# A change to a kernel

A Trainium2 kernel in raw Bass. Each change is traced through the code before it is run; then its result is given, and at the end why.

## The inputs

From the reference program:

~~~python
D_MODEL = 1024
BATCH = 1
SEQ = 1024
DEPTH = 1
DEC_BATCH = 8
DEC_SEQ = 8
PAST_LEN = 1024
PAGE_SIZE = 128
SB_HEADS = 8
SB_HEAD_DIM = 64
SB_WIDTH = SB_HEADS * SB_HEAD_DIM
Q_BLOCK = 128
SB_BIAS_INIT = -6.0
SSM_INNER = D_MODEL
SSM_HEAD_DIM = 64
SSM_HEADS = SSM_INNER // SSM_HEAD_DIM
SSM_GROUPS = 2
SSM_STATE = 128
CONV_WIDTH = 4
SSM_CHUNK = 128
CONV_DIM = SSM_INNER + 2 * SSM_GROUPS * SSM_STATE
PEER_HEADS = 8
PEER_KEYS = 128
PEER_EXPERTS = PEER_KEYS * PEER_KEYS
PEER_KEY_DIM = 256
PEER_TOPK = 16
PEER_TOKEN_BLOCK = 128
EPS = 1e-6
IN_SPLIT_SIZES = (SB_WIDTH, SB_WIDTH, SB_WIDTH, SSM_INNER, CONV_DIM, SSM_HEADS, D_MODEL, D_MODEL)
IN_PROJ_COLS = 3 * SB_WIDTH + SSM_INNER + CONV_DIM + SSM_HEADS + 2 * D_MODEL
kernel_name = 'hybrid_stickbreak_ssd_peer_decode_step'
~~~

The reference program's inputs, by name, type and shape:

~~~text
x_prompt: float32 [1, 1024, 1024]
x_sample: float32 [8, 8, 1024]
cache_k: float32 [1, 80, 128, 8, 64]
cache_v: float32 [1, 80, 128, 8, 64]
state_conv: float32 [1, 8, 3, 1536]
state_ssm: float32 [1, 8, 16, 64, 128]
page_table: int32 [8, 8]
c_prompt: float32 [1, 1024]
c_sample: float32 [8, 1024]
norm1_w: float32 [1, 1024]
norm2_w: float32 [1, 1024]
w_ada: float32 [1, 1024, 6144]
b_ada: float32 [1, 6144]
w_in: float32 [1, 1024, 6160]
sb_bias: float32 [1, 8]
conv_w: float32 [1, 4, 1536]
conv_b: float32 [1, 1536]
dt_bias: float32 [1, 16]
a_log: float32 [1, 16]
d_skip: float32 [1, 16]
ssm_norm_w: float32 [1, 1024]
w_br_attn: float32 [1, 512, 1024]
w_br_ssm: float32 [1, 1024, 1024]
w_out: float32 [1, 1024, 1024]
peer_w_query: float32 [1, 1024, 2048]
peer_keys1: float32 [1, 128, 128]
peer_keys2: float32 [1, 128, 128]
peer_u: float32 [1, 16384, 1024]
peer_v: float32 [1, 16384, 1024]
norm_f_w: float32 [1024]
~~~

## The kernel

This version passes the check below. Parts that the changes do not touch are left out, as marked.

~~~python
from contextlib import ExitStack, contextmanager
import numpy as np
import concourse.bass as bass
from concourse import mybir
ALU = mybir.AluOpType
ACT = mybir.ActivationFunctionType
AX = mybir.AxisListType
F32 = mybir.dt.float32
F16 = mybir.dt.float16
I32 = mybir.dt.int32
U32 = mybir.dt.uint32
P = 128
D = 1024
KC = D // P
SEQ = 1024
NSEQ = 8
LS = 8
TS = NSEQ * LS
# ... lines 19 to 21 left out
HEADS, HD = 8, 64
AW = HEADS * HD
SH, SP_ = 16, 64
NG, NST = 2, 128
CW = 4
CONV = D + 2 * NG * NST
# ... lines 28 to 34 left out
EH, TOPK, NK = 8, 16, 128
GRP = 4
NGRP = NK // GRP
TB = 32
TD = (TILES - 1) * P - TS
NTB = TD // TB
DSPLITS = ((0, TD // 2), (TD // 2, TD // 2))
ND = len(DSPLITS)
FULL = EH * TOPK
BLOCKS = 2
NROWS = BLOCKS * FULL
# ... lines 46 to 60 left out
MOD_FIRST = 2 * KC
# ... lines 62 to 70 left out
    def __init__(self, eng, sem, passed=None):
        self.eng, self.sem, self.passed, self.base, self.n = eng, sem, passed, 0, 0
# ... lines 73 to 90 left out
def constants():
# ... lines 92 to 102 left out
    same = r // LS == q // LS
    c[:TS, C_BTRI:C_BTRI + TS] = same & (r <= q)
    c[:TS, C_BSTRICT:C_BSTRICT + TS] = same & (r < q)
    c[:TS, C_SEQ:C_SEQ + NSEQ] = r // LS == np.arange(NSEQ)[None, :]
    p = np.arange(P)
    c[:, C_PAIR:C_PAIR + TS] = p[:, None] % TS == np.arange(TS)[None, :]
    odd = p // LS % 2
    c[:, C_SIDE], c[:, C_SIDE + 1] = 1 - odd, odd
    return c
def build(nc, a):
    with ExitStack() as top:
        taken = []
        def sem(name):
            taken.append(nc.alloc_semaphore(name=name))
            return taken[-1]
        def keep(name, shape, dt=F32):
            return top.enter_context(nc.sbuf_tensor(name, shape, dt))
# ... lines 120 to 132 left out
        a["u_rows"] = nc.dram_tensor("tmp_u_rows", (NK, P, D), F32, kind="Internal").ap()
        with nc.sbuf_tensor("dt_tok", [P, TILES + 1, SH], F32) as s["dt_tok"]:
            with nc.sbuf_tensor("q", [HD, 2, SEQ], F32) as s["q"], nc.sbuf_tensor("k", [HD, 2, SEQ], F32) as s["k"], \
                    nc.sbuf_tensor("v_tok", [P, TILES + 1, AW], F32) as s["v_tok"]:
                with nc.sbuf_tensor("in_ring", [P, RING, KC, P], F32) as s["w_in"]:
                    s["w_in_loaded"] = [sem(f"w_in{u}") for u in range(RING)]
                    with nc.sbuf_tensor("x", [P, KC, T], F32) as s["x"]:
# ... lines 140 to 145 left out
            with nc.sbuf_tensor("y", [P, KC, T], F32) as s["y"]:
                ssd_phase(nc, a, s, sem)
                with nc.sbuf_tensor("x_again", [P, KC, T], F32) as s["x"]:
# ... lines 149 to 155 left out
        with nc.sbuf_tensor("u_chunks", [P, 4, KC, P], F32) as s["u"], \
                nc.sbuf_tensor("u_parts", [P, 2, 4, KC, P], F16) as s["u16"], \
                nc.sbuf_tensor("score_space", [P, 2 * 2 * EH * NK], F32) as s["scores"], \
                nc.sbuf_tensor("onehot_space", [P, 7 * SUB * NK], F16) as s["onehots"], \
                nc.sbuf_tensor("cand_space", [P, 2, EH, NCAND], F32) as s["cands"]:
            s["first"] = first_group(s)
            with nc.sbuf_tensor("h_parts", [P, 2, KC, T], F16) as s["h16"], \
                    nc.sbuf_tensor("row_top", [P, BLOCKS, 2 * EH, TOPK], F32) as s["row_top"], \
                    nc.sbuf_tensor("row_top_i", [P, BLOCKS, 2 * EH, TOPK], U32) as s["row_top_i"]:
# ... lines 165 to 170 left out
def first_group(s):
    spare = s["cands"][:, :, :, :].rearrange("p c h n -> p (c h n)").bitcast(F16)
    n = GRP * TD
    def v_part(x, j):
        return spare[:, x * D:(x + 1) * D] if j == GRP - 1 else s["u16"][:, x, j, :, :].rearrange("p k e -> p (k e)")
# ... lines 176 to 180 left out
class Norm:
    def __init__(self, nc, sem, name, src, squares, s, psum, chunks=KC, rstd=None, splits=SPLITS):
# ... lines 183 to 197 left out
    def roots(self, act):
        for i, (t0, n) in enumerate(self.splits):
# ... lines 200 to 206 left out
        def add(k, i):
            t0, n = self.splits[i]
            return pe.matmul(self.psum[:, i, 0:n], ones, self.sq[:, k, t0:t0 + n], start=(k == 0),
                             stop=(k == self.chunks - 1))
# ... lines 211 to 219 left out
    def vector(self, dve):
        for i, (t0, n) in enumerate(self.splits):
# ... lines 222 to 225 left out
def modulated(dve, link, s, src, dst, norm_w, shift, scale, scaled, bound=None):
# ... lines 227 to 231 left out
    if bound is not None:
# ... lines 233 to 236 left out
        link.link(dve.tensor_scalar(bound[:, 0:1], bound[:, 0:1], D ** 0.5 * (1 + 2.0 ** -10), None, ALU.mult))
        link.link(dve.tensor_tensor(bound[:, 0:1], bound[:, 0:1], bound[:, 1:2], ALU.max))
        link.mark(dve.tensor_scalar(bound[:, 0:1], bound[:, 0:1], 2.0, None, ALU.mult))
    def per_seq(t):
        return t[:, :, 1:].unsqueeze(3).to_broadcast([P, KC, NSEQ, LS])
# ... lines 242 to 244 left out
    own = dst[:, :, SEQ:T].rearrange("p k (s l) -> p k s l", l=LS)
# ... lines 246 to 253 left out
    def __init__(self, nc, ctx, sem, name, tops, ring, spare=()):
        self.tops, self.ring = tops, ring
# ... lines 256 to 270 left out
    def vector(self, dve, turn, per, k, first=0):
# ... lines 272 to 276 left out
class Turned:
    FILLS = 2
    def __init__(self, nc, ctx, sem, name, a, s, sweep, banks):
        self.a, self.s, self.sweep, self.banks = a, s, sweep, banks
        self.rows = ctx.enter_context(nc.sbuf_tensor(name + "_rows", [P, 2, D], F32))
# ... lines 282 to 288 left out
        at = k * self.FILLS + fill
# ... lines 290 to 298 left out
    def scalar(self, act, turn, per, k, fill, first=0):
        at, slot = k * self.FILLS + fill, k % 2
        if fill == 0:
            act.wait_ge(self.stored[slot], turn * (16 * per // 2) + 16 * (k // 2 + 1))
        act.wait_ge(self.turned, turn * (per * self.FILLS) + at + 1)
        act.copy(self.rows[:, slot, fill * 512:(fill + 1) * 512],
                 self.banks[at % len(self.banks)]).then_inc(self.taken, 1)
        if fill == self.FILLS - 1:
# ... lines 307 to 310 left out
            act.dma_start(to, self.rows[:, slot, :]).then_inc(self.stored[slot], 16)
# ... lines 312 to 318 left out
class Scales:
    ROWS, N = 32, 3
# ... lines 321 to 358 left out
def product(pe, bank, left, right, first, last):
    for x, parts in ((0, (0, 1)), (1, (0,))):
        for q, (t0, n) in enumerate(SPLITS):
# ... lines 362 to 369 left out
def ada_phase(nc, a, s, sem):
    N = 1 + NSEQ
    GROUP = 4
    GROUPS = MOD_FIRST // GROUP
    with ExitStack() as ctx:
        ring = ctx.enter_context(nc.sbuf_tensor("ada_ring", [P, MOD_FIRST, KC, P], F32))
        cond = ctx.enter_context(nc.sbuf_tensor("cond", [P, KC, N], F32))
        rows = ctx.enter_context(nc.sbuf_tensor("mod_rows", [N, MOD_FIRST, P], F32))
# ... lines 378 to 389 left out
        with nc.Block() as block:
# ... lines 391 to 412 left out
            def _(pe):
# ... lines 414 to 427 left out
                for c in range(MOD_FIRST):
                    mm = pe.transpose(turn_ps[:, c, :], rows[:, c, :], s["const"][0:N, C_ID:C_ID + N])
                mm.then_inc(mod_turned, 1)
            @block.vector
            def _(dve):
                def copy_rows(g):
                    dve.wait_ge(mod_summed, g + 1)
                    dve.tensor_copy(rows[:, g * GROUP:(g + 1) * GROUP, :].rearrange("q c m -> q (c m)"),
# ... lines 436 to 446 left out
def project_phase(nc, a, s, sem):
    TURNS = NCH // RING
    with ExitStack() as ctx:
        def sb(name, shape):
            return ctx.enter_context(nc.sbuf_tensor(name, shape, F32))
        ring, w_in = s["w_in"], s["w_in_loaded"]
# ... lines 453 to 461 left out
        raw_s = sb("raw_s", [P, NSEQ, CW - 1 + LS])
# ... lines 463 to 491 left out
        with nc.Block() as block:
# ... lines 493 to 502 left out
            def _(sp):
# ... lines 504 to 512 left out
                for u in range(2):
                    rows = slice(u * HD, (u + 1) * HD)
                    sp.dma_start(s["q"][:, u, :], a["proj"][0, rows, 0:SEQ]).then_inc(heads_in, 16)
                    sp.dma_start(s["k"][:, u, :], a["k_out"][0, rows, 0:SEQ]).then_inc(heads_in, 16)
# ... lines 517 to 572 left out
            def _(act):
# ... lines 574 to 589 left out
                def take(i, func, row0, dest, swept, last=False):
                    for u in range(RING):
# ... lines 592 to 601 left out
                        for j, (t0, n) in enumerate(SPLITS):
# ... lines 603 to 621 left out
                with act.Fori(CH_X // RING, CH_G // RING) as i:
                    act.wait_ge(unit_ready, i + 1)
                    for u in range(RING):
                        b = u % 2
                        for j, (t0, n) in enumerate(SPLITS):
# ... lines 627 to 630 left out
                            if own < n:
                                ins = act.activation(raw_s[:, :, CW - 1:], ps[:, b * NS + j, own:n].rearrange(
                                    "p (s l) -> p s l", l=LS), ACT.Copy, scale=unit[:, :])
# ... lines 634 to 652 left out
            def _(dve):
# ... lines 654 to 679 left out
                def convolve(c):
# ... lines 681 to 683 left out
                    cs = conv[:, SEQ:T].rearrange("p (s l) -> p s l", l=LS)
# ... lines 685 to 687 left out
                    at_s = link.mark(dve.tensor_scalar(cs, raw_s[:, :, 0:LS], tap(0), bias,
                                                       ALU.mult, ALU.add))
                    for j in range(1, CW):
# ... lines 691 to 695 left out
                        ins = dve.scalar_tensor_tensor(cs, raw_s[:, :, j:j + LS], tap(j), cs,
# ... lines 697 to 700 left out
                    dve.tensor_copy(out[:, 1:, :], raw_s[:, :, LS:LS + CW - 1]).then_inc(convolved, 1)
# ... lines 702 to 771 left out
def attend_phase(nc, a, s, sem):
    with ExitStack() as ctx:
        def sb(name, shape):
            return ctx.enter_context(nc.sbuf_tensor(name, shape, F32))
# ... lines 776 to 789 left out
        ROWS = 2 * LS
# ... lines 791 to 847 left out
        V_LOAD_AT = {step: k for k, step in enumerate((*range(1, 9), *range(13, 21)))}
        V_SWEEP_AT = {step: k for k, step in enumerate((*range(3, 11), *range(16, 24)))}
# ... lines 850 to 856 left out
        with nc.Block() as block:
            @block.sync
            def _(sp):
# ... lines 860 to 867 left out
                def load(h, u):
                    row = h * HD if isinstance(h, int) else bass.ds(h * HD, HD)
                    rows = slice(row, row + HD) if isinstance(h, int) else row
                    sp.dma_start(q[:, u, :], q_rows[rows, 0:SEQ]).then_inc(qk_in[u], 16)
                    sp.dma_start(k[:, u, :], k_rows[rows, 0:SEQ]).then_inc(qk_in[u], 16)
# ... lines 873 to 929 left out
            def _(pe):
# ... lines 931 to 940 left out
                def past_scores(i, qs):
# ... lines 942 to 946 left out
                    for q in qs:
# ... lines 948 to 953 left out
                        rows = qz[:, i, q * P:(q + 1) * P]
                        keys = kp[:, q, :, :].rearrange("p j k -> p (j k)")
                        for b in range(2):
                            mm = pe.matmul(zp[:, b * 512:(b + 1) * 512], rows, keys[:, b * 512:(b + 1) * 512],
# ... lines 958 to 1065 left out
            def _(dve):
# ... lines 1067 to 1073 left out
                def blocks():
# ... lines 1075 to 1085 left out
                    for g in range(2):
                        rows = slice(g * HD, (g + 1) * HD)
                        for c in range(NC_):
                            ins = dve.tensor_copy(skewed[rows, c, :, g * LS:(g + 1) * LS],
                                                  qd[rows, c, :].rearrange("p (q l) -> p q l", l=LS))
                    ins.then_inc(ready, 1)
                def new_part(n):
# ... lines 1093 to 1105 left out
                    if n == 7:
                        dve.wait_ge(new_act, 3)
                        for g in range(2):
                            ins = dve.tensor_tensor(
                                new_rows.rearrange("p c (q g l) -> p c q g l", g=2, l=LS)[:, :, :, g, :],
                                wn.rearrange("p (c g) (q l) -> p c g q l", g=2, l=LS)[:, :, g, :, :],
                                strict_s[:, 0:NC_, :].rearrange("p h (q l) -> p h q l", l=LS), ALU.mult)
                        ins.then_inc(new_ready, 1)
                def sample(i, u, n):
# ... lines 1115 to 1122 left out
                    if step == at["soften"]:
# ... lines 1124 to 1127 left out
                        dve.tensor_copy(later_s[:, NPAGE - 1, :].rearrange("p (q g l) -> p g q l", g=2, l=LS),
                                        soft_new[:, heads, :].rearrange("p g (q l) -> p g q l", l=LS))
# ... lines 1130 to 1200 left out
            def _(act):
# ... lines 1202 to 1222 left out
                def keep_values(i):
                    act.wait_ge(op_done, i * 2 + 2)
                    for e in range(2):
                        rows = slice(e * HD, e * HD + ROWS)
                        ins = act.copy(o_rows[rows, :, :], op[rows, :].rearrange("p (x d) -> p x d", d=P))
                    ins.then_inc(o_kept, 1)
                def take_past(i):
# ... lines 1230 to 1232 left out
                    for g in range(2):
                        rows = slice(g * HD, (g + 1) * HD)
                        to = o_s[rows, at, :].rearrange("p o (x e l) -> p (o x) e l", e=2, l=LS)
                        ins = act.copy(to, src[rows, :, :, g * LS:(g + 1) * LS])
# ... lines 1237 to 1262 left out
                def head(i, u):
# ... lines 1264 to 1275 left out
                    def weigh(n):
                        _, _, off = STEPS[n]
                        act.wait_ge(weighted, base + n + 1)
                        if n >= 2:
                            act.wait_ge(pv_done, base + n - 1)
                        act.activation(wgt[:, n % 2, off:HALF], zs[:, n % 4, off:HALF], ACT.Exp,
                                       bias=bias).then_inc(w_ready, 1)
                    def take(half, after):
                        act.wait_ge(pv_done, base + after)
                        rows = slice(half * HD, (half + 1) * HD)
                        act.copy(out[rows, u, :], os_[rows, :]).then_inc(o_taken, 1)
                    log(0)
                    act.wait_ge(o_out[u], (i + 1) * 32)
                    for n in range(1, NSTEP):
                        log(n)
                        weigh(n - 1)
# ... lines 1292 to 1296 left out
                    weigh(NSTEP - 1)
# ... lines 1298 to 1307 left out
def ssd_phase(nc, a, s, sem):
    with ExitStack() as ctx:
        def sb(name, shape):
            return ctx.enter_context(nc.sbuf_tensor(name, shape, F32))
        def ps(name, cols):
            return ctx.enter_context(nc.psum_tensor(name, [P, cols], F32))
# ... lines 1314 to 1317 left out
        st = sb("st", [P, D])
# ... lines 1319 to 1322 left out
        xdt_ = sb("xdt", [P, 2, SH, SP_])
        xend_ = sb("xend", [P, 2, SH, SP_])
# ... lines 1325 to 1327 left out
        grow_ = sb("grow", [P, 2, SH, P])
# ... lines 1329 to 1331 left out
        bc_ps, acs_ps = ps("bc_ps", 512), ps("acs_ps", 512)
        st_ps = xt_ps
        PART = SH // 4
        xc_in, zc_in = [sem(f"ssd_x_in{r}") for r in range(3)], [sem(f"ssd_z_in{r}") for r in range(2)]
        dta_done, spread, xt_done, bc_done = sem("dta_done"), sem("spread"), sem("xt_done"), sem("bc_done")
        xdt_ready, cbm_ready, seg_part, st_taken = (
            sem("xdt_ready"), sem("cbm_ready"), sem("seg_part"), sem("state_taken"))
        grown, seg_exp, tail_in, y_done, st_done, taken = (
            sem("grown"), sem("seg_exp"), sem("tail_in"), sem("y_done"), sem("st_done"), sem("ssd_taken"))
# ... lines 1341 to 1352 stand in the diff
        HALF_RING = RING // 2
        mod_ps = acs_ps[0:1 + NSEQ, :]
        mod_rows = s["h"][0:1 + NSEQ, :, :].rearrange("q k t -> q (k t)")[:, 0:(NMOD - MOD_FIRST) * P].rearrange(
            "q (c m) -> q c m", m=P)
        ada_in, mod_summed, mod_kept = sem("ada_rest_in"), sem("mod_rest_summed"), sem("mod_rest_kept")
        mod_turned = sem("mod_rest_turned")
        h1 = sb("h1", [P, 2, D])
        def heads(t, g):
            return t[:, g * PER_G:(g + 1) * PER_G, :]
        with nc.Block() as block:
            @block.sync
            def _(sp):
# ... lines 1365 to 1375 left out
                    sp.dma_start(zc[:, c % 2, :, 0:cols.stop - cols.start], z_rows[:, :, cols]).then_inc(zc_in[c % 2], 16)
                for c in range(2):
                    load_x(c)
                for c in range(TILES + 1):
                    if c < TILES:
                        sp.wait_ge(mod_summed, c + 1)
                        at = c * RING + MOD_FIRST
                        sp.dma_start(ring[:, :, :, :],
                                     a["w_ada"][at:at + RING].rearrange("c p k m -> p c k m")).then_inc(ada_in, 16)
# ... lines 1385 to 1401 stand in the diff
            @block.tensor
            def _(pe):
                def tri(n):
                    return const[0:n, C_TRI:C_TRI + n] if n == P else const[0:n, C_BTRI:C_BTRI + n]
                def transposed(c, n):
                    pe.wait_ge(xc_in[c % 3], 16 * (c // 3 + 1))
                    if c >= 2:
                        pe.wait_ge(st_taken, c - 1)
                    for k in range(KC):
# ... lines 1411 to 1432 left out
                def results(c, heads_):
# ... lines 1434 to 1439 left out
                    for h in heads_:
                        rows, k = (h % 2) * SP_, h // 2
                        out = y_ps[rows:rows + SP_, k * P:(k + 1) * P]
                        pe.matmul(out, xdt_[:, r, h, :], seg_[:, r, h, :], start=True, stop=False)
                        mm = pe.matmul(out, st[:, h * SP_:(h + 1) * SP_], grow_[:, r, h, :], start=False, stop=True)
# ... lines 1445 to 1495 left out
                both(TILES, n)
                pe.matmul(acs_ps[0:n, 0:SH], tri(n), dta[0:n, TILES, :], start=True, stop=True).then_inc(acs_done, 1)
                for k in range(4):
                    spread_out(TILES, n, k)
                xdt, seg, grow, xend, btok = (x[:, 0] for x in (xdt_, seg_, grow_, xend_, btok_))
                pe.wait_ge(tail_in, TILES + 1)
                for h in range(SH):
                    rows, c = (h % 2) * SP_, h // 2
# ... lines 1504 to 1514 stand in the diff
                    pe.wait_ge(own_b, q + 1)
                    if q:
                        pe.wait_ge(s_free, q)
                    for g in range(NG):
                        mm = pe.matmul(st_ps[:, g * 512:(g + 1) * 512], bseq[0:n, q % 2, g, :],
                                       heads(xend, g)[0:n], start=True, stop=True)
                    mm.then_inc(st_done, 1)
            @block.scalar
# ... lines 1523 to 1549 left out
            def _(dve):
# ... lines 1551 to 1559 left out
                for rows, t in ((P, slice(0, TILES)), (TS, slice(TILES, TILES + 1))):
                    dt = s["dt_tok"][0:rows, t, :]
                    link.link(dve.tensor_tensor(dt, dt, dta[0:rows, t, :], ALU.max))
                    w = neg_a[0:rows, :].unsqueeze(1).to_broadcast([rows, t.stop - t.start, SH])
                    link.link(dve.scalar_tensor_tensor(dta[0:rows, t, :], dt, -1.0, w, ALU.mult, ALU.mult))
# ... lines 1565 to 1567 left out
                def start(c, n):
# ... lines 1569 to 1573 left out
                    for g in range(NG):
                        ins = dve.tensor_tensor(
                            heads(xdt_[:, r], g)[0:n],
                            xt_ps[0:n, g * 512:(g + 1) * 512].rearrange("p (h k) -> p h k", k=SP_),
                            s["dt_tok"][0:n, c, g * PER_G:(g + 1) * PER_G].unsqueeze(2).to_broadcast([n, PER_G, SP_]),
# ... lines 1579 to 1595 left out
                def scale(c, n):
                    r = c % 2
                    grow = grow_[:, r]
                    if n == P:
                        link.link(dve.tensor_copy(decay_[:, r, :], grow[:, :, P - 1]))
                    else:
                        own = grow[:, :, 0:n].rearrange("p h (q l) -> p h q l", l=LS)[:, :, :, LS - 1]
                        link.link(dve.tensor_copy(growth[:, :, :], own))
                    for g in range(NG):
                        ct = xc[:, c % 3, KC + NG + g, 0:n].unsqueeze(1).to_broadcast([P, PER_G, n])
                        x = heads(grow, g)[:, :, 0:n]
# ... lines 1607 to 1626 left out
                def prepare(c):
# ... lines 1628 to 1633 left out
                    dve.tensor_tensor(xend_[:, r, :, :], xdt_[:, r, :, :],
                                      end[:, :].unsqueeze(2).to_broadcast([P, SH, SP_]),
                                      ALU.mult).then_inc(tail_in, 1)
                def finish(c):
                    dve.wait_ge(y_done, c + 1)
                    st3 = st[:, :].rearrange("p (h k) -> p h k", k=SP_)
                    link.link(dve.tensor_tensor(st3, st3, decay_[:, c % 2, :].unsqueeze(2).to_broadcast([P, SH, SP_]),
# ... lines 1641 to 1653 left out
                xdt, seg, grow, xend, btok = (x[:, 0] for x in (xdt_, seg_, grow_, xend_, btok_))
# ... lines 1655 to 1662 left out
                last = seg[0:n, :, 0:n].rearrange("p h (q l) -> p h q l", l=LS)[:, :, :, LS - 1]
                pick = h1[0:n, 0, 0:SH * NSEQ].rearrange("p (h q) -> p h q", q=NSEQ)
                mask = const[0:n, C_SEQ:C_SEQ + NSEQ]
                link.link(dve.tensor_tensor(pick, last, mask.unsqueeze(1).to_broadcast([n, SH, NSEQ]), ALU.mult))
                link.link(dve.tensor_reduce(end[0:n, :], pick, AX.X, ALU.add))
                kernel_(TILES, n)
                dve.tensor_tensor(xend[0:n, :, :], xdt[0:n, :, :],
                                  end[0:n, :].unsqueeze(2).to_broadcast([n, SH, SP_]), ALU.mult).then_inc(tail_in, 1)
                for q in range(NSEQ):
                    slot = q % 2
                    if q >= 2:
                        dve.wait_ge(st_done, TILES + q - 1)
# ... lines 1675 to 1684 stand in the diff
                dve.wait_ge(y_done, TILES + 1)
                close(TILES, slice(SEQ, T), n)
                dve.wait_ge(taken, TILES + 3)
def add_gated(dve, link, dst, gate, src, src_sample, spare):
    for t0, ap in src:
        n = ap.shape[-1]
        dve.scalar_tensor_tensor(dst[:, t0:t0 + n], ap, gate[:, 0:1], dst[:, t0:t0 + n], ALU.mult, ALU.add)
    own = dst[:, SEQ:T].rearrange("p (q l) -> p q l", l=LS)
    g = gate[:, 1:].unsqueeze(2).to_broadcast([P, NSEQ, LS])
    link.link(dve.tensor_tensor(spare, src_sample.rearrange("p (q l) -> p q l", l=LS), g, ALU.mult))
    return dve.tensor_tensor(own, own, spare, ALU.add)
def merge_phase(nc, a, s, sem):
    with ExitStack() as ctx:
        def sb(name, shape):
            return ctx.enter_context(nc.sbuf_tensor(name, shape, F32))
# ... lines 1700 to 1705 left out
        spare = sb("spare", [P, 2, NSEQ, LS])
# ... lines 1707 to 1727 left out
        with nc.Block() as block:
# ... lines 1729 to 1736 left out
            def _(sp):
# ... lines 1738 to 1750 left out
                for u in range(2):
                    sp.wait_ge(br_taken, (KC - 2 + u + 1) * NS)
                    sp.dma_start(wb[:, u, :, :], a["w_out"][u]).then_inc(out_in[u], 16)
                with sp.Fori(1, KC // 2) as i:
                    for u in range(2):
                        sp.wait_ge(mix_done, (i - 1) * (2 * NS) + (u + 1) * NS)
                        sp.dma_start(wb[:, u, :, :], a["w_out"][i * 2 + u]).then_inc(out_in[u], 16)
# ... lines 1758 to 1761 left out
            def _(pe):
# ... lines 1763 to 1767 left out
                with pe.Fori(0, KC // 2) as i:
                    for u in range(2):
                        pe.wait_ge(br_in[u], (i + 1) * 64)
                        for j, (t0, n) in enumerate(SPLITS):
# ... lines 1772 to 1778 left out
                        for j, (t0, n) in enumerate(SPLITS):
# ... lines 1780 to 1788 left out
                with pe.Fori(0, KC // 2) as i:
                    for u in range(2):
                        pe.wait_ge(out_in[u], (i + 1) * 16)
                        pe.wait_ge(mix_taken, i * 2 + u + 1)
                        for j, (t0, n) in enumerate(SPLITS):
# ... lines 1794 to 1815 left out
            def _(dve):
# ... lines 1817 to 1830 left out
                with dve.Fori(0, KC // 2) as i:
                    for u in range(2):
                        dve.wait_ge(br_in[u], (i + 1) * 64)
                        for j, (t0, n) in enumerate(SPLITS):
# ... lines 1835 to 1844 left out
                with dve.Fori(0, KC // 2) as i, link.turns(i, KC // 2, 2):
                    for u in range(2):
# ... lines 1847 to 1851 left out
                        src = [(t0, ps[:, u * NS + j, 0:min(n, SEQ - t0)]) for j, (t0, n) in enumerate(SPLITS)]
# ... lines 1853 to 1859 left out
def query_phase(nc, a, s, sem):
    with ExitStack() as ctx:
        def sb(name, shape, dt=F32):
            return ctx.enter_context(nc.sbuf_tensor(name, shape, dt))
# ... lines 1864 to 1866 left out
        wq16 = s["onehots"][:, 0:4 * D].rearrange("p (c x k e) -> p c x k e", c=2, x=2, k=KC)
        qh = s["onehots"][:, 4 * D:4 * D + 4 * T].bitcast(F32).rearrange("p (c t) -> p c t", c=2)
# ... lines 1869 to 1887 left out
        with nc.Block() as block:
# ... lines 1889 to 1913 left out
            def _(pe):
                def queries(c, beside=None):
# ... lines 1916 to 1920 left out
                    for q, (t0, n) in enumerate(SPLITS):
# ... lines 1922 to 1933 left out
                def scores(c):
                    pe.wait_ge(q_taken, 4 + (c + 1) * NS)
                    for b, (t0, t1) in enumerate(BANK):
# ... lines 1937 to 1951 left out
            def _(act):
                def take(c):
                    if c >= 2:
                        act.wait_ge(sc_done, (c - 1) * 3)
                    for q, (t0, n) in enumerate(SPLITS):
# ... lines 1957 to 1985 left out
            def _(dve):
                link = Chain(dve, chain)
                def take(c):
                    if c >= 2:
                        dve.wait_ge(sc_out[c % 2], 16 * (c // 2))
                    for b, (t0, t1) in enumerate(BANK):
# ... lines 1992 to 2072 left out
    def chunk(self, per=1, off=0, to=1):
        n = (self.n + off) // to * per
        return n if self.i is None else self.i * (TURN // to * per) + n
def dots_phase(nc, a, s, sem):
    with ExitStack() as ctx:
        def sb(name, shape, dt=F32):
            return ctx.enter_context(nc.sbuf_tensor(name, shape, dt))
# ... lines 2080 to 2104 left out
        gl = sb("gelu", [P, 2, TD])
        RR = 4
        spare = sb("u_rows_in", [P, RR - 1, D])
        row = [s["rstd"][:, 0:D]] + [spare[:, r, :] for r in range(RR - 1)]
        h_tok = [s["h16"][:, x, :, TD:T].bitcast(F32) for x in range(BLOCKS)]
        w_stage = s["h"][:, :, :].rearrange("p k t -> p (k t)")[:, 0:2 * NK * TB].rearrange(
            "p (u e t) -> p u e t", u=2, t=TB)
        ps = ctx.enter_context(nc.psum_tensor("dot_ps", [P, ND, 512], F32))
        w_ps = ctx.enter_context(nc.psum_tensor("w_ps", [P, 4, 512], F32))
# ... lines 2114 to 2120 stand in the diff
        rows_kept, row_dotted, row_acted = sem("rows_kept"), sem("row_dotted"), sem("row_acted")
        tok_turned, tok_taken = sem("h_tok_turned"), sem("h_tok_taken")
        val_ready, val_exp, picked, turned, placed, kept = (
            sem("val_ready"), sem("val_exp"), sem("picked"), sem("turned"), sem("placed"), sem("kept"))
        left_ready, second_ready, right_ready, w_done, w_taken = (
            sem("left_ready"), sem("second_ready"), sem("right_ready"), sem("w_done"), sem("w_taken"))
        chain, passed = sem("dots_chain"), sem("dots_passed")
        scales = Scales(nc, lambda n, shape, dt=F32: sb(n + "_v", shape, dt), lambda n: sem(n + "_v"), s, side_ps)
        const, units = s["const"], s["units"]
        group = s["first"]
        EARLY = NTB - P // 2 // TB
# ... lines 2132 to 2153 left out
        def due(x, q):
            slot = x * ND + q
            return [n for n in range(WG) if 4 + n * 28 // WG == slot]
        def due_last(x, q):
            slot = x * ND + q
            return [n for n in range(WG // 2) if 2 + n * 7 // (WG // 2) == slot]
# ... lines 2160 to 2167 left out
        with nc.Block() as block:
            @block.sync
            def _(sp):
# ... lines 2171 to 2195 left out
                for r in range(2):
                    sp.wait_ge(w_out[r], 16 * (EARLY // 2 + 1))
# ... lines 2198 to 2202 left out
                for r in range(2):
                    sp.wait_ge(g_out[r], 16 * GRP // 2)
                sp.dma_start(group["g"], a["g"][0:GRP].rearrange("e p t -> p e t")).then_inc(g_in, 16)
                for r in range(2):
                    sp.wait_ge(w_out[r], 16 * (NTB // 2 + 1))
                load_w(EARLY, NTB)
# ... lines 2209 to 2219 left out
            def _(pe):
# ... lines 2221 to 2247 left out
                def dots(at, beside=None):
                    pe.wait_ge(u_split, at.chunk(off=1))
                    for q, (t0, n) in enumerate(DSPLITS):
# ... lines 2251 to 2287 left out
            def _(act):
# ... lines 2289 to 2295 left out
                def gelu(at, beside=None):
                    r = at.n % 2
                    if at.i is not None or at.n >= 2:
                        act.wait_ge(g_out[r], at.chunk(16, 0, 2))
                    for q, (t0, n) in enumerate(DSPLITS):
# ... lines 2301 to 2306 left out
                    act.dma_start(a["g"][at.chunk()], gl[:, r, :]).then_inc(g_out[r], 16)
# ... lines 2308 to 2315 left out
                def weights(t, n):
                    r = (n // 8) % 2
                    if n % 8 == 0:
                        act.wait_ge(w_out[r], t * 32 + 16 * (n // 16 + 1))
# ... lines 2320 to 2324 left out
                    if n % 8 == 7:
                        act.wait_ge(w_taken, t * WG + (n + 1 + 4))
                        act.dma_start(a["w"][t * 4 + n // 8], w_stage[:, r, :, :]).then_inc(w_out[r], 16)
# ... lines 2328 to 2340 left out
                for r in range(2):
                    act.sem_inc(w_out[r], 16)
# ... lines 2343 to 2372 left out
                for x in range(TAIL):
# ... lines 2374 to 2382 left out
                    if at.n + 2 < NK:
                        lead_part(at)
                    if x == TAIL - 1:
                        lead_v(2)
                    gelu(at, beside)
                    if x == TAIL - 3:
                        lead_v(0)
                    if x == TAIL - 2:
                        lead_v(1)
# ... lines 2392 to 2400 stand in the diff
                g = pick[:, 2, :].rearrange("p (h k) -> p h k", k=TOPK)
                chosen = top_f[:, :, :].rearrange("p (h e) k -> p h e k", e=2)
                lanes_k = lane_k[:, :].unsqueeze(1).to_broadcast([P, HK, TOPK])
                lanes = lane[:, :, :].unsqueeze(1).to_broadcast([P, SUB // 2, NK, 2])
                def done():
                    link.wait(link.base + link.n)
                def apart():
                    done()
                    dve.sem_inc(passed, 1)
# ... lines 2410 to 2426 left out
                def select(t, piece):
# ... lines 2428 to 2464 left out
                    if piece == 10:
# ... lines 2466 to 2469 left out
                        for n, (by, op) in enumerate(((4, ALU.logical_shift_right), (15, ALU.bitwise_and),
# ... lines 2471 to 2555 left out
                rows = iter(range(NROWS))
                def dot_rows(n):
                    for _ in range(n):
                        dot_row(next(rows))
# ... lines 2560 to 2607 left out
                def rest_v(at, j):
                    dve.wait_ge(v_hi, at + 1)
                    dve.scalar_tensor_tensor(group["v_part"](1, j), group["v"][:, j, :],
                                             units[:, V_SCALE:V_SCALE + 1], group["v_part"](0, j), ALU.mult,
                                             ALU.subtract).then_inc(v_split, 1)
                def weigh(j):
                    if j == 0:
                        dve.wait_ge(g_in, 16)
                        dve.wait_ge(w_in, 32)
                    x = group["w"][:, :, j, :]
                    dve.tensor_tensor(x, x, by_block(group["g"][:, j, :]), ALU.mult).then_inc(weighed, 1)
                def rest_a(j):
                    dve.wait_ge(a_hi, j + 1)
                    dve.scalar_tensor_tensor(by_block(group["a"][:, 1, j, :]), group["w"][:, :, j, :],
# ... lines 2622 to 2631 stand in the diff
                dve.wait_ge(row_acted, 1)
                dve.tensor_tensor(s["row_coef"][:, :], row_dot[:, :], s["row_gate"][:, :], ALU.mult)
def sums_phase(nc, a, s, sem):
    with ExitStack() as ctx:
        def sb(name, shape, dt=F32):
            return ctx.enter_context(nc.sbuf_tensor(name, shape, dt))
        group = s["first"]
        w = [group["w"], sb("w_groups", [P, NTB, GRP, TB])]
        gl = group["g"]
        v = [group["v"], sb("v_group", [P, GRP, D])]
        v16_odd = sb("v_parts", [P, 2, GRP, D], F16)
# ... lines 2643 to 2646 left out
        spare = sb("rows_in", [P, RR - 1, D])
        row = [s["rstd"][:, 0:D]] + [spare[:, r, :] for r in range(RR - 1)]
# ... lines 2649 to 2701 left out
        with nc.Block() as block:
            @block.sync
            def _(sp):
                def load_v(g, r):
                    sp.dma_start(v[r][:, :, :], a["v"][g]).then_inc(v_in[r], 16)
                def load_w(g, r):
                    cols = slice(g * GRP, (g + 1) * GRP) if isinstance(g, int) else bass.ds(g * GRP, GRP)
                    sp.dma_start(w[r].rearrange("p b e t -> p b (e t)"),
                                 a["w"][:, :, cols, :].rearrange("b p e t -> p b (e t)")).then_inc(w_in[r], 16)
                def load_g(g):
# ... lines 2712 to 2717 stand in the diff
                    for k in range(KC):
                        if k == 0:
                            sp.wait_ge(v_split, LAST * GRP)
                        if k == 3:
                            sp.wait_ge(a_split, LAST * GRP)
                        if k == 6:
                            sp.wait_ge(row_added, 1 + NROWS)
                        sp.dma_start(x_of(k), a["x_mid"][:, k, :]).then_inc(x_in, 16)
# ... lines 2726 to 2744 left out
            def _(pe):
# ... lines 2746 to 2756 left out
                def total(g, r, i):
                    pe.wait_ge(v_split, g * GRP + GRP)
                    pe.wait_ge(a_split, g * GRP + GRP)
                    for m in range(KC):
                        for q, (t0, n) in enumerate(DSPLITS):
# ... lines 2762 to 2784 left out
                for k in (0, *range(DVE_ADDS + 1, KC)):
# ... lines 2786 to 2789 left out
                    for q, (t0, n) in enumerate(DSPLITS):
# ... lines 2791 to 2795 left out
            def _(act):
# ... lines 2797 to 2804 left out
                    act.wait_ge(sum_done, g * PER)
                    act.wait_ge(v_in[r], i * 16 + 16 * r)
                    for j in range(GRP):
                        lead_v(r, j)
                    for j in range(GRP):
                        lead_a(g, r, j)
                def turn(g, r, i):
                    if not isinstance(g, int) or g < LAST:
                        parts(g + 1, 1 - r, i + r)
                act.sem_inc(v_hi, GRP)
                act.sem_inc(a_hi, GRP)
                rounds(act, turn)
                def take_back(b):
                    act.wait_ge(back_done, b + 1)
                    x = back_ps.rearrange("p (k t) -> p k t", t=P)
                    k = slice(b % 2 * 4, (b % 2 + 1) * 4)
                    act.copy(big[b // 2][:, k, :], x).then_inc(back_taken, 1)
                def square(k):
                    act.wait_ge(dense_gated, k + 1)
                    if k > 2:
                        act.wait_ge(squares_added, k - 2)
                    act.activation(square_of(k), acc[:, k, 0:TD], ACT.Square).then_inc(norm.squared, 1)
                act.wait_ge(weighed, NGRP * GRP)
# ... lines 2828 to 2842 left out
            def _(dve):
                link = Chain(dve, chain)
                def weigh(g, r, i, js):
                    for j in js:
                        if j == 0:
                            dve.wait_ge(w_in[r], i * 16 + 16)
                            dve.wait_ge(g_in, g * 16)
                        x = w[r][:, :, j, :]
                        dve.tensor_tensor(x, x, flat(gl[:, j, :]), ALU.mult).then_inc(weighed, 1)
                def rest_v(g, r, js):
                    for j in js:
                        dve.wait_ge(v_hi, g * GRP + j + 1)
                        dve.scalar_tensor_tensor(v_part(r, 1, j), v[r][:, j, :], units[:, V_SCALE:V_SCALE + 1],
                                                 v_part(r, 0, j), ALU.mult, ALU.subtract).then_inc(v_split, 1)
                def rest_a(g, r, js):
                    for j in js:
                        dve.wait_ge(a_hi, g * GRP + j + 1)
                        dve.scalar_tensor_tensor(flat(a16[r][:, 1, j, :]), w[r][:, :, j, :],
                                                 units[:, A_SCALE:A_SCALE + 1], flat(a16[r][:, 0, j, :]),
                                                 ALU.mult, ALU.subtract).then_inc(a_split, 1)
                def add(g, m):
                    for q, (t0, n) in enumerate(DSPLITS):
                        at = m * ND + q
                        if held(at) and g < LAST:
                            continue
                        dve.wait_ge(sum_done, (g + 1) * PER + at + 1)
                        x = acc[:, m, t0:t0 + n]
                        if g == 0 or held(at):
                            ins = dve.tensor_scalar(x, ps[:, bank(at), 0:n], sum_unit[:, :], None, ALU.mult)
                        else:
                            ins = dve.scalar_tensor_tensor(x, ps[:, bank(at), 0:n], sum_unit[:, :], x, ALU.mult,
                                                           ALU.add)
                        ins.then_inc(held_taken if held(at) else sum_taken, 1)
                def add_row(n):
                    dve.wait_ge(row_in[n % RR], 16 * (n // RR + 1))
                    dve.wait_ge(row_added, n + 1)
# ... lines 2879 to 2889 stand in the diff
                        if more:
                            if m < 2:
                                weigh(n, o, k, (2 * m, 2 * m + 1))
                            elif m < 4:
                                rest_v(n, o, (2 * m - 4, 2 * m - 3))
                            elif m < 6:
                                rest_a(n, o, (2 * m - 8, 2 * m - 7))
                        add(g, m)
                        if g == LAST:
# ... lines 2899 to 2911 left out
                def gated_rows():
                    dve.wait_ge(back_taken, BACKS)
                    own = acc[:, :, SEQ:T].rearrange("p k (q l) -> p k q l", l=LS)
                    gate = s["mod"][:, 5 * KC:6 * KC, 1:].unsqueeze(3).to_broadcast([P, KC, NSEQ, LS])
# ... lines 2916 to 2935 left out
                                            units[:, V_UNIT:V_UNIT + 1], ALU.mult))
                link.link(dve.memset(acc[:, :, TD:T], 0.0))
                dve.sem_inc(row_added, 1)
                for g in range(NGRP):
                    turn(g, g % 2, g // 2)
                norm.vector(dve)
                for k in range(KC):
                    x = acc[:, k, :]
                    dve.scalar_tensor_tensor(x, x, s["par"][:, W_NF + k:W_NF + k + 1], s["rstd"][:, :], ALU.mult,
                                             ALU.mult).then_inc(y_ready, 1)
            @block.gpsimd
            def _(pool):
                def fetch_row(n):
                    if n >= RR:
                        pool.wait_ge(row_added, n - RR + 1 + 1)
                    pool.indirect_dma_start(
                        row[n % RR], None, a["v"].rearrange("g p j d -> (g p j) d"),
                        bass.IndirectOffsetOnAxis(s["row_v"][:, n:n + 1], axis=0)).then_inc(row_in[n % RR], 16)
                for n in range(NROWS):
                    fetch_row(n)
                pool.wait_ge(rows_squared, 1)
                for i, n in enumerate((4, 2)):
                    if i > 0:
                        pool.wait_ge(rows_folded, i)
                    to = row_squares[:, 0:n, :]
                    pool.tensor_tensor(to, to, row_squares[:, n:2 * n, :], ALU.add).then_inc(rows_folded, 1)
OUTS = {
    "y_out": (P, KC, T), "k_out": (4, P, T), "v_out": (T, AW), "conv_out": (P, 12, 1 + NSEQ, CW - 1),
    "ssm_out": (1 + NSEQ, NST, D),
# ... lines 2965 to 2972 left out
def laid_out(i):
    x = np.concatenate([i["x_prompt"][0], i["x_sample"].reshape(TS, D)])
    c = np.concatenate([i["c_prompt"], i["c_sample"]])
    w = i["w_in"][0]
    ends = np.cumsum([0, AW, AW, AW, D, CONV, SH, D, D])
    q, k, v, z, xbc, dt, ga, gs = (w[:, ends[n]:ends[n + 1]] for n in range(8))
    par = np.concatenate([
        channels(i["norm1_w"][0]), channels(i["norm2_w"][0]), channels(i["norm_f_w"]),
        channels(i["ssm_norm_w"][0]), channels(np.repeat(i["d_skip"][0], SP_)), channels(i["b_ada"][0]),
# ... lines 2982 to 2985 left out
    return {
# ... lines 2987 to 2995 left out
        "state_ssm": i["state_ssm"][0].reshape(NSEQ, D, NST).transpose(0, 2, 1),
# ... lines 2997 to 3001 left out
        "w_out": chunked(i["w_out"][0]),
# ... lines 3003 to 3005 left out
        "v": i["peer_v"][0].reshape(NK, NGRP, GRP, D).transpose(1, 0, 2, 3),
    }
SCRATCH = {"proj": (NCH, P, T), "o": (AW, T), "x_mid": (P, KC, T), "w": (NTB, P, NK, TB)}
def kernel(**inputs):
# ... lines 3010 to 3022 left out
    y = r["y_out"].transpose(2, 1, 0).reshape(T, D)
# ... lines 3024 to 3026 left out
    ssm = r["ssm_out"].transpose(0, 2, 1).reshape(1 + NSEQ, SH, SP_, NST)
    return (
        y[None, :SEQ], y[SEQ:].reshape(NSEQ, LS, D),
        k[:SEQ].reshape(1, 1, SEQ, HEADS, HD), v[:SEQ].reshape(1, 1, SEQ, HEADS, HD),
        conv[None, :1], ssm[None, :1],
        k[SEQ:].reshape(1, NSEQ, LS, HEADS, HD), v[SEQ:].reshape(1, NSEQ, LS, HEADS, HD),
        conv[None, 1:], ssm[None, 1:],
    )
~~~

## The check

Each version is built for the chip and then run in the instruction-level simulator with its race detector on. The run must end, and the outputs must be finite and agree with the reference within bounds. A version can fail by a data race, a semaphore race, a deadlock, NaN or inf, wrong values, a read of memory that it has not written, or a refusal by the build. The simulator fills memory that was never written with NaN and refuses most reads of bytes that still belong to an earlier tile.

## Change 1, to the kernel above

~~~diff
--- before.py
+++ after.py
@@ -1341,12 +1341,12 @@
         b_ready, acs_done, dta_ready = sem("b_ready"), sem("acs_done"), sem("dta_ready")
         dt_act = sem("dt_act")
         chain = sem("ssd_chain")
-        h0_in, st_out = [sem(f"h0_in{u}") for u in range(2)], [sem(f"st_out{u}") for u in range(2)]
+        h0_in, st_out = [sem(f"h0_in{u}") for u in range(3)], [sem(f"st_out{u}") for u in range(2)]
         last_out = sem("last_out")
         own_b, s_free = sem("own_b"), sem("s_free")
         const, par = s["const"], s["par"]
         ident = const[:, C_ID:C_ID + P]
-        h0 = sb("h0", [P, 2, D])
+        h0 = sb("h0", [P, 3, D])
         bseq = sb("bseq", [P, 2, NG, NST])
         growth = sb("growth", [P, SH, NSEQ])
         ring = sb("ada_rest", [P, RING, KC, P])
@@ -1385,17 +1385,17 @@
                     if c + 2 <= TILES:
                         load_x(c + 2)
                     load_z(c)
+                def load_state(q):
+                    sp.dma_start(h0[:, q % 3, :], a["state_ssm"][q]).then_inc(h0_in[q % 3], 16)
+                for q in range(3):
+                    load_state(q)
                 sp.wait_ge(taken, TILES + 2)
                 sp.dma_start(a["ssm_out"][0], st[:, :]).then_inc(last_out, 16)
                 for q in range(NSEQ):
-                    if q >= 2:
-                        sp.wait_ge(s_free, q - 1)
-                    sp.dma_start(h0[:, q % 2, :], a["state_ssm"][q]).then_inc(h0_in[q % 2], 16)
-                    if q >= 1:
-                        sp.wait_ge(s_free, q)
-                        sp.dma_start(a["ssm_out"][q], h1[:, (q - 1) % 2, :]).then_inc(st_out[(q - 1) % 2], 16)
-                sp.wait_ge(s_free, NSEQ)
-                sp.dma_start(a["ssm_out"][NSEQ], h1[:, (NSEQ - 1) % 2, :]).then_inc(st_out[(NSEQ - 1) % 2], 16)
+                    sp.wait_ge(s_free, q + 1)
+                    if q + 3 < NSEQ:
+                        load_state(q + 3)
+                    sp.dma_start(a["ssm_out"][q + 1], h1[:, q % 2, :]).then_inc(st_out[q % 2], 16)
                 for u in range(2):
                     sp.wait_ge(st_out[u], 16 * (NSEQ // 2))
                 sp.wait_ge(last_out, 16)
@@ -1504,11 +1504,11 @@
                     pe.matmul(y_ps[rows:rows + SP_, c * P:c * P + n], xdt[0:n, h, :], seg[0:n, h, 0:n],
                               start=(c % 4 == 0), stop=True, skip_group_check=True)
                 for q in range(NSEQ):
-                    pe.wait_ge(h0_in[q % 2], 16 * (q // 2 + 1))
+                    pe.wait_ge(h0_in[q % 3], 16 * (q // 3 + 1))
                     for h in range(SH):
                         rows, c = (h % 2) * SP_, h // 2
                         mm = pe.matmul(y_ps[rows:rows + SP_, c * P + q * LS:c * P + (q + 1) * LS],
-                                       h0[:, q % 2, h * SP_:(h + 1) * SP_], grow[:, h, q * LS:(q + 1) * LS],
+                                       h0[:, q % 3, h * SP_:(h + 1) * SP_], grow[:, h, q * LS:(q + 1) * LS],
                                        start=False, stop=True, skip_group_check=True)
                     if q == NSEQ - 1:
                         mm.then_inc(y_done, 1)
@@ -1675,10 +1675,10 @@
                         dve.wait_ge(st_out[slot], 16 * (q // 2))
                     dve.tensor_scalar(bseq[0:n, slot, :, :], btok[0:n, :, :], mask[:, q:q + 1], None,
                                       ALU.mult).then_inc(own_b, 1)
-                    dve.wait_ge(h0_in[slot], 16 * (q // 2 + 1))
+                    dve.wait_ge(h0_in[q % 3], 16 * (q // 3 + 1))
                     link.link(dve.tensor_tensor(
                         h1[:, slot, :].rearrange("p (h k) -> p h k", k=SP_),
-                        h0[:, slot, :].rearrange("p (h k) -> p h k", k=SP_),
+                        h0[:, q % 3, :].rearrange("p (h k) -> p h k", k=SP_),
                         growth[:, :, q].unsqueeze(2).to_broadcast([P, SH, SP_]), ALU.mult))
                     dve.wait_ge(st_done, TILES + q + 1)
                     dve.tensor_tensor(h1[:, slot, :], h1[:, slot, :], st_ps[:, 0:1024], ALU.add).then_inc(s_free, 1)
@@ -2114,7 +2114,7 @@
         pick_ps = ctx.enter_context(nc.psum_tensor("pick_ps", [P, 512], F32))
         side_ps = ctx.enter_context(nc.psum_tensor("side_ps", [P, 512], F32))
         dot_done, gelu_done = sem("dot_done"), sem("gelu_done")
-        g_out = [sem(f"g_out{r}") for r in range(2)]
+        g_out = s["g_out"] = [sem(f"g_out{r}") for r in range(2)]
         w_out = [sem(f"w_out{r}") for r in range(2)]
         sc_in, tile_read = sem("sc_in"), sem("tile_read")
         row_in = [sem(f"u_row_in{r}") for r in range(RR)]
@@ -2392,9 +2392,6 @@
                         lead_v(GRP - 1)
                         act.wait_ge(row_dotted, NROWS)
                         act.activation(row_dot[:, :], row_dot[:, :], ACT.Gelu_apprx_tanh).then_inc(row_acted, 1)
-                for r in range(2):
-                    act.wait_ge(g_out[r], 16 * NK // 2)
-                    act.wait_ge(w_out[r], 16 * (NTB // 2 + 1))
             @block.vector
             def _(dve):
                 link = Chain(dve, chain)
@@ -2622,10 +2619,10 @@
                                              units[:, A_SCALE:A_SCALE + 1], by_block(group["a"][:, 0, j, :]), ALU.mult,
                                              ALU.subtract).then_inc(a_split, 1)
                 rest_v(0, 0)
+                for j in range(GRP):
+                    weigh(j)
                 rest_v(1, 1)
                 rest_v(2, GRP - 1)
-                for j in range(GRP):
-                    weigh(j)
                 rest_v(3, 2)
                 for j in range(GRP):
                     rest_a(j)
@@ -2712,6 +2709,8 @@
                     cols = slice(g * GRP, (g + 1) * GRP) if isinstance(g, int) else bass.ds(g * GRP, GRP)
                     sp.dma_start(gl[:, :, :], a["g"][cols, :, :].rearrange("e p t -> p e t")).then_inc(g_in, 16)
                 sp.sem_inc(w_in[0], 16)
+                for r in range(2):
+                    sp.wait_ge(s["g_out"][r], 16 * NK // 2)
                 load_w(1, 1)
                 load_v(1, 1)
                 def load_x():
@@ -2879,11 +2878,25 @@
                     to, x = big[n // FULL], row[n % RR].rearrange("p (k d) -> p k d", d=P)
                     dve.scalar_tensor_tensor(to, x, s["row_coef"][:, n:n + 1], to, ALU.mult,
                                              ALU.add).then_inc(row_added, 1)
+                def first_turn(m, rows, n, o, k):
+                    for at, x in enumerate(rows):
+                        if 2 + at * (KC - 2) // len(rows) == m:
+                            add_row(x)
+                    if m == KC // 2:
+                        weigh(n, o, k, range(GRP))
+                    if m == KC // 2 + 1:
+                        rest_v(n, o, range(GRP))
+                    if m == KC // 2 + 2:
+                        rest_a(n, o, range(GRP))
                 def turn(g, r, i):
                     more = g < LAST
                     n, o, k = g + 1, 1 - r, i + r
                     rows = range(NROWS * g // WORKED, NROWS * (g + 1) // WORKED) if g < WORKED else ()
                     for m in range(KC):
+                        if g == 0:
+                            add(g, m)
+                            first_turn(m, rows, n, o, k)
+                            continue
                         for at, x in enumerate(rows):
                             if at * KC // len(rows) == m:
                                 add_row(x)
~~~

### Trace

1. Hunks in order.
- `ssd_phase` setup: `h0_in` grows from 2 to 3 semaphores, and `h0` from `[P, 2, D]` to `[P, 3, D]` (4096 more bytes per partition).
- SSD sync queue: states 0 to 2 load before `taken`; a loop then waits `s_free`, loads `q + 3` and stores `h1`.
- SSD tensor and vector queues: `h0` and `h0_in` are indexed by `q % 3`, with the threshold on `q // 3`.
- `dots_phase`: `g_out` is published as `s["g_out"]`; the scalar queue's closing waits on `g_out` and `w_out` go.
- `dots_phase` vector tail: four `weigh(j)` calls move ahead of `rest_v(1, 1)`.
- `sums_phase` sync: two `g_out` waits before `load_w(1, 1)`.
- `sums_phase` vector: turn 0 uses `add` followed by `first_turn`.

2. `h0` loads, counted by hand. Slot 0 takes q = 0, 3, 6 with thresholds 16, 32, 48. Slot 1 takes 1, 4, 7 with the same thresholds. Slot 2 takes 2, 5 with 16, 32. `load_state(q + 3)` is guarded by `q + 3 < NSEQ`, so trips 0 to 4 load states 3 to 7. All eight are loaded exactly once, and every threshold is reached.

3. Can state 3 overwrite slot 0 while it is being read? The load follows `sp.wait_ge(s_free, 1)`. The vector increment of `s_free` follows `dve.wait_ge(st_done, TILES + q + 1)`, and its own `h0` read is held by `link.link` and precedes it. On the tensor queue the `h0` matmuls of q precede the `st_ps` matmuls that carry `st_done`. The Trainium skill's TensorE page states that matmuls start and complete in program order. Both readers are therefore done. At q = 4 the load of state 7 into slot 1 follows `s_free >= 5`, and state 4 has the same two readers.

4. Can an increment meet a wait out of turn on `h0_in`? The second increment on slot 0 is issued only after `s_free >= 1`. By then the vector wait for 16 has passed, and so has the tensor wait, through `st_done`. One DMA is in flight per semaphore, as the DMA page's warning asks.

5. `h1` stores. Trip q waits `s_free >= q + 1` and stores slot `q % 2` to `ssm_out[q + 1]`. The old code stored the same slot to the same row one trip later. For q = 2 the vector queue waits `st_out[0] >= 16`, which the store of q = 0 supplies. Trip 0 places `load_state(3)` before that store, and it needs nothing further. The last trip q = 7 stores row 8; each `st_out` then reaches 64, which is `16 * (NSEQ // 2)`. No cycle appears: sample 0 needs only the prefetched state 0.

6. The early loads move ahead of `sp.wait_ge(taken, TILES + 2)`. That wait also guards the store of `st`, and it still stands before that store. `h0` is its own tensor, not a view of `st` or `h1`, so nothing printed writes it earlier in this phase. The growth is small and the phase total cannot be formed, because many allocations are left out.

7. The removed `w_out` waits. Does any later reader depend on them? The dots sync queue has `sp.wait_ge(w_out[r], 16 * (NTB // 2 + 1))` before `load_w(EARLY, NTB)`, at the same count. All stores from `w_stage` and into `a["w"]` are thus still complete before that phase ends.

8. The removed `g_out` waits. Stores of chunks 0 to 127 come from `gl[:, r, :]`, 64 per semaphore, totalling 1024 = `16 * NK // 2`. The new waits ask for 1024 on both semaphores before the sync queue loads groups in `sums_phase`. `load_g` runs on that same queue, so the DRAM reads of `a["g"]` for groups 1 onward follow the completed stores. Group 0 was fetched earlier under its own `g_out` wait. The names exist, since `dots_phase` sets `s["g_out"]` before sums runs, and `sem` stores its handle in the top-level `taken`. Any release between phases is left out.

9. The store's source is `gl`, an SBUF tensor of the dots context. Can `sums_phase` reuse its bytes while the last store still reads them? Loads into `w_groups` and `v_group` by the sync queue come after the waits. Writes to `v_parts` need `v_in[1]`, so they follow too. The Pool queue does not: for n below RR, `fetch_row` writes `row[n]` with no wait, and rows 1 to 3 lie in `rows_in`. Row 0 lies in `s["rstd"]`, outside `gl`. Whether `rows_in` lands on the former `gl` depends on allocations in both phases that are left out. Sums places 13,312 + 16,384 + 16,384 bytes of new groups ahead of it. The overlap cannot be established, so it stays the principal open risk.

10. The dots tail with `weigh` moved forward. `weigh(0)` waits `g_in` and `w_in`. Those loads depend on stores the scalar queue has issued: the first four `g` chunks and the `w` blocks. Could the scalar queue need `v_split` from the later `rest_v` calls first? Among printed lines it waits `row_dotted`, and no printed line makes those loads wait for this group's `v_split`. `weigh` changes `group["w"]` in place, whereas `rest_v` reads `group["v"]` and the `v_part` half 0, and writes half 1. Counts remain four each on `weighed` and `v_split`; `rest_a` still follows all of them.

11. Turn 0 of sums. `add(0, m)` waits for `sum_done` at PER + at + 1, an offset already in the passing code. Those products are group 0's and need only the first GRP splits. The group 1 work moves to m = 4 (`weigh`), m = 5 (`rest_v`) and m = 6 (`rest_a`). Could the delay make a cycle? Tensor's `total(0)` does not need group 1; the adds drain its banks as before, and `total(1)` waits for splits of 8, which turn 0 reaches at m = 6. The scalar queue runs `parts(1)` with `sum_done >= PER`, then all `lead_v`, then `lead_a` against `weighed`. `weigh` at m = 4 satisfies `lead_a`; `lead_v` needs `v_in[1] >= 16`, from the initial load. The ring closes.

12. Row coverage in turn 0: `2 + at * 6 // len(rows)` starts at 2 and ends at most at 7, so every row is added once and in order. Pool's reuse wait still sees rising `row_added`. The `add` for g = 0 writes columns below TD, while the memset covers TD onward, so the order against row work is free. `weigh` receives `range(GRP)`, and its j = 0 branch waits both inputs. The `more` test is not needed at g = 0 because group 1 exists.

13. Nothing printed leads to a failure. The changed state ring closes by `st_done` followed by `s_free`, and turn 0 closes by the full set of group 1 splits before `total(1)`. The riskiest new access is the early sums traffic beside the last `gl` store. The `g_out` waits close it for the synchronised loads; for `rows_in` the layout is hidden. A data race there is the leading alternative, with lack of SBUF space behind it. The forecast is a pass.

Verdict before the run: it passes the check (chance of passing: 72 in 100).

### Result

The version failed with a data race.

~~~text
RaceCondition: Single-core race (core 0)
WRITE(rows_in) without proper synchronization with prior op READ(gelu) that updates g_out1 to 1024, but this WRITE only waited on g_out1 >= 1008 since its last clear or decrement (106 increments before that are not counted). Both are SDMA packets (numbered per (queue, engine) ring, over the whole run, in the order their producers registered them): prior is packets on HWDGE queue of Activation (qActDynamicHW) engines 0,1,2,3,4,5,6,7,8,9,10,11,12,13,14,15 (#405 on engine 0); current is packets on SWDGE queue 0 (qPoolDynamic) engines 0,1,2,3,4,5,6,7,8,9,10,11,12,13,14,15 (#753 on engine 0): diffe [cut]
Prior Instruction I-24686 : ACT DMACopy wait:S[gelu_done]>=256 out=[dt.float32@tmp_g_set+13524992:[[832, 128], [1, 832]]] in=[dt.float32@gelu_set+832:[[1664, 128], [1, 832]]] queue=qActDynamicHW mode=Copy oob_is_err=True cce_op=AluOpType.bypass single_packet=False ant_dge_precooked=True  update:S[g_out1]+=16
Current Instruction I-31241 :  PL DMACopy out=[dt.float32@rows_in_set:[[4096, 128], [1, 1024]]] in=[dt.float32@in_v_set:[[1024, 16384], [1, 1024]], dt.uint32@row_v_set+1:[[256, 128], [1, 1]], R[Pool_last_index_31239]] queue=qPoolDynamic mode=Copy oob_is_err=True cce_op=AluOpType.bypass single_packet=False ant_dge_precooked=False  update:S[row_in1]+=16
~~~

## Trying a fix

Step 9 found this: `row_in1` is `fetch_row(1)` filling `rows_in`; the prior read is chunk 127's store from `gl`, raising `g_out1` to 1024, while Pool is ordered only after 1008. Pool needs both 1024 waits before row 1; sync's waits do not order it.

~~~diff
--- before.py
+++ after.py
@@ -2966,4 +2966,7 @@
                         bass.IndirectOffsetOnAxis(s["row_v"][:, n:n + 1], axis=0)).then_inc(row_in[n % RR], 16)
                 for n in range(NROWS):
+                    if n == 1:
+                        for r in range(2):
+                            pool.wait_ge(s["g_out"][r], 16 * NK // 2)
                     fetch_row(n)
                 pool.wait_ge(rows_squared, 1)
~~~

Each `g_out` totals 64 stores of 16, so both waits for 1024 end, and every write into `rows_in` then follows the last reads of `gl`. Those stores were issued in the previous phase, so no cycle arises, and no space is added. Row 0 stays early because it lies in `s["rstd"]`. The remaining risk is an early vector or scalar write in left-out lines onto bytes of `gl` outside `rows_in`. Chance of passing: 84 in 100.

The patched version passed the check.

The run confirms that holding Pool's fetches from row 1 on cures the race: the added waits are real ordering, not a quieter check. It was not run on a chip. The try says "Pool needs both 1024 waits", but the message shows the need for `g_out1` alone; no run tested `g_out0` apart. The patch gives up only the overlap of those fetches with the last `gl` stores. Change 1 otherwise stays.

## Why change 1 failed

The rule is that bytes of a released SBUF tensor may be written only after the earlier accesses to them have completed, and each queue that writes them needs that order; after another queue's DMA it gets it by its own wait or through a semaphore raised by a queue that already has it. The Trainium skill's DMA page supplies the other half: the ordering a kernel author has is the completion semaphore. Here the store runs on the Activation queue and the fetch on the Pool queue, so ring order does not help. Before the change, the scalar queue's closing waits on `g_out` gave that order by holding the dots phase open until every store out of `gl` had landed.

A chip would be exposed too: a late store could read fetched rows and corrupt `a["g"]`. How often timing allows it is not shown.

The trace in hindsight. Step 9 reached the exact pair: "`fetch_row` writes `row[n]` with no wait, and rows 1 to 3 lie in `rows_in`". It then left the overlap open because the layout is hidden, and step 13 ranked it only as the leading alternative. The addresses are indeed not printed. What was printed is that the removed waits were the closing guard for `gl`, that `gl` is a tensor of the dots context, and that the Pool queue gained no replacement; that pointed to a data race more strongly than a 72 for passing allows.

Step 13's "Nothing printed leads to a failure" is too strong, since the removed guard and Pool's fetches without a wait are both printed. Step 9's 13,312 bytes for `w_groups` checks: `NTB * GRP * TB` is `TD * GRP`, and the message's row of 1664 elements for two slots gives `TD` = 832, so 832 × 4 × 4 = 13,312 bytes. Step 9's "rows 1 to 3" is wrong, however: it takes the `RR = 4` of `dots_phase`, while the message's `rows_in` row of 4096 elements is `RR - 1` = 4 rows of 1024, so `RR` is 5 in `sums_phase` and rows 1 to 4 lie in `rows_in`. Step 7's reading of the `w_out` waits stands: the message does not name them, and the patched version passes without them.

To carry over. When a wait that closes a phase is moved to one queue of the next phase, list every other queue that writes reused SBUF early, Pool's DMAs included, and find what orders its writes after the last accesses that another queue's DMAs make to the old buffer: its own wait, or a semaphore raised by a queue that already has that order.
